# A change to a kernel

A Trainium2 kernel in Tile. Each change is traced through the code before it is run; then its result is given, and at the end why.

## The inputs

From the reference program:

~~~python
D_MODEL = 1024
BATCH = 1
SEQ = 512
DEPTH = 2
GRID_W = 64
CTX_LEN = 256
EPS = 1e-6
ATT_HEADS = 6
ATT_KV_HEADS = 2
HEAD_DIM = 64
ATT_W = ATT_HEADS * HEAD_DIM
KV_W = ATT_KV_HEADS * HEAD_DIM
ROPE_AXIS_DIM = HEAD_DIM // 2
ROPE_THETA = 10000.0
Q_BLOCK = 128
SSD_HEADS = 6
SSD_HEAD_DIM = 64
SSD_W = SSD_HEADS * SSD_HEAD_DIM
SSD_GROUPS = 2
SSD_STATE = 64
SSD_CONV = 3
SSD_CHUNK = 128
SSD_CONV_CH = SSD_W + 2 * SSD_GROUPS * SSD_STATE
HY_W = 256
HY_ORDER = 2
HY_SHORT = 3
HY_BANDS = 16
HY_POS_DIM = 1 + 2 * HY_BANDS
HY_FILTER_HID = 64
HY_FAST_DECAY = 0.3
HY_SLOW_DECAY = 1.5
HY_TARGET = 1e-2
MIX_W = ATT_W + SSD_W + HY_W
D_IN = ATT_W + 2 * KV_W + SSD_W + SSD_CONV_CH + 2 * SSD_HEADS + (HY_ORDER + 1) * HY_W
N_EXPERTS = 16
N_GROUPS = 4
EXPERTS_PER_GROUP = N_EXPERTS // N_GROUPS
GROUP_SCORE_TOPK = 2
TOP_K = 2
D_FF = 256
kernel_name = 'hybrid_ssd_hyena_gqa_moe_prefix_dit'
~~~

The reference program's inputs, by name, type and shape:

~~~text
x: float32 [1, 512, 1024]
c: float32 [1, 1024]
ctx: float32 [1, 256, 1024]
c_ctx: float32 [1024]
w_mod: float32 [2, 1024, 6144]
b_mod: float32 [2, 6144]
g_mix: float32 [2, 1024]
g_ffn: float32 [2, 1024]
w_in: float32 [2, 1024, 2444]
q_norm: float32 [2, 64]
k_norm: float32 [2, 64]
ssd_conv_w: float32 [2, 3, 640]
ssd_conv_b: float32 [2, 640]
ssd_dt_bias: float32 [2, 2, 6]
ssd_a_log: float32 [2, 2, 6]
ssd_d: float32 [2, 6]
ssd_norm: float32 [2, 384]
hy_conv_w: float32 [2, 3, 768]
hy_conv_b: float32 [2, 768]
hy_w1: float32 [2, 33, 64]
hy_b1: float32 [2, 64]
hy_freq: float32 [2, 64]
hy_w2: float32 [2, 64, 64]
hy_b2: float32 [2, 64]
hy_w3: float32 [2, 64, 1024]
hy_bias: float32 [2, 2, 256]
w_out: float32 [2, 1024, 1024]
w_router: float32 [1024, 16]
router_bias: float32 [16]
w_gate: float32 [2, 16, 1024, 256]
w_up: float32 [2, 16, 1024, 256]
w_down: float32 [2, 16, 256, 1024]
g_final: float32 [1024]
~~~

## The kernel

This version passes the check below. Parts that the changes do not touch are left out, as marked.

~~~python
import math
from contextlib import ExitStack
import numpy as np
import concourse.bass as bass
import concourse.tile as tile
from concourse import mybir
F32 = mybir.dt.float32
F32R = mybir.dt.float32r
BF16 = mybir.dt.bfloat16
I32 = mybir.dt.int32
AF = mybir.ActivationFunctionType
OP = mybir.AluOpType
AX = mybir.AxisListType
P = 128
D = 1024
NLAT = 512
NCTX = 256
NT = NLAT + NCTX
TL = NLAT // P
TA = NT // P
DEPTH = 2
EPS = 1e-6
NE = 16
HD = 64
MAGIC = 12582912.0
COL_HY, COL_XBC, COL_Z, COL_Q, COL_KV, COL_DT = 1676, 1024, 640, 0, 384, 1664
WI_HY, WI_XBC, WI_Z = 0, 6 * 1024, 11 * 1024
WI_Q = 14 * 1024
WI_KV = WI_Q + 8 * 384
WI_N = WI_KV + 8 * 268
C_ID, C_TF, C_TB, C_TS, C_ONE = 0, 128, 256, 384, 512
C_COS, C_SIN = 640, 768
C_I16, C_R16 = 896, 912
C_G4, C_R4 = 928, 932
C_ETH = 936
C_GM = 952
C_OV = C_GM
C_IO = C_OV + 16
C_TK = C_IO + P
C_TI = C_TK + TA
C_G2 = C_TI + 36
C_N = C_G2 + 6
V_C = 0
V_L = 16
VL_GM, VL_GF, VL_BM, VL_XW, VL_XB, VL_HW, VL_HB, VL_SN, VL_SD = 0, 8, 16, 64, 79, 84, 102, 108, 111
VL_N = 114
R_Q, R_K, R_DTB, R_AL = 0, 64, 128, 140
RL_N = 152
R_RB = DEPTH * RL_N
R_N = R_RB + NE
RE, HE = 8, 12
PW = (0.7, 1.5)
RW = (0.5, 0.5)
FW = (1, 1, 2)
NS = 1
KD = (6, 2)
NPE = (6, 3)
def tile_kernel(tc, I, out, dbg=None):
    nc = tc.nc
    es = ExitStack()
    ACT, DVE, POOL, PE, SP = nc.scalar, nc.vector, nc.gpsimd, nc.tensor, nc.sync
    const = es.enter_context(tc.tile_pool(name="const", bufs=1))
    sm = es.enter_context(tc.tile_pool(name="sm", bufs=3))
    psum = es.enter_context(tc.tile_pool(name="psum", bufs=5, space=bass.MemoryType.PSUM))
    turn = [0]
    def bank(dt=F32, kind="a"):
        if kind is None:
            turn[0] += 1
            kind = "aababaab"[turn[0] % 8]
        return psum.tile([P, 512], dt, name="bank", tag=kind, bufs=5 if kind == "a" else 3)
    def dump(name, ap):
        if dbg is not None and name in dbg:
            SP.dma_start(dbg[name], ap)
    def f(ap):
        return ap.bitcast(F32)
    vec = const.tile([P, V_L + DEPTH * VL_N], F32, name="vec")
    SP.dma_start(vec, I["vec"])
    cst = const.tile([P, C_N], F32, name="cst")
    SP.dma_start(cst, I["cst"])
    row = const.tile([P, R_N], F32, name="row")
    wr = const.tile([P, 8, 32], F32, name="wr")
    ident = cst[:, C_ID:C_ID + P]
    identr = const.tile([P, P], F32R, name="identr")
    ACT.copy(identr, ident)
    trib = const.tile([P, 2, P], BF16, name="trib")
    DVE.tensor_copy(trib[:, 0], cst[:, C_TS:C_TS + P])
    DVE.tensor_copy(trib[:, 1], cst[:, C_ONE:C_ONE + P])
    eps = const.tile([P, 1], F32, name="eps")
# ... lines 89 to 95 left out
    kd[0, 1] = tc.dram_tile([2, 1, P, 1024], F32, name="kd0c")
    ar = [tc.dram_tile([TA * 12, P], F32, name=f"ar{l}") for l in range(DEPTH)]
    def lv(l, o, n=1):
        return vec[:, V_L + l * VL_N + o:V_L + l * VL_N + o + n]
    def split(pool, src, hi, lo, lo_eng=None):
        ACT.copy(hi, src)
        (lo_eng or DVE).tensor_sub(lo, src, f(hi))
    def split_in(pool, nm, n, src, raws, his, lo_eng=None):
        raw = pool.tile([P, n], F32, name=f"r{nm}", tag=f"r{nm}", bufs=raws)
        w = src.shape[-1]
        SP.dma_start(raw[:, 0:w], src)
        hi = pool.tile([P, n], F32R, name=f"h{nm}", tag=f"h{nm}", bufs=his)
        lo = pool.tile([P, n], F32R, name=f"l{nm}", tag=f"l{nm}", bufs=his)
        split(pool, raw[:, 0:w], hi[:, 0:w], lo[:, 0:w], lo_eng)
        return hi, lo
    def mm3(o, lh, ll, rh, rl, start, stop):
        PE.matmul(o, lh, rh, start=start, stop=False)
        PE.matmul(o, lh, rl, start=False, stop=False)
        PE.matmul(o, ll, rh, start=False, stop=stop)
    c32 = const.tile([P, 8, 32], F32, name="c32")
# ... lines 116 to 118 left out
    mcol = [const.tile([P, 48, 2], F32, name=f"mcol{l}") for l in range(DEPTH)]
    def adaln(l, c0, c1, wp, mb=6):
        for ch in range(c0, c1):
            ps = bank(kind="b")
            for h in range(4):
                raw = wp.tile([P, 2, 256], F32, name="mraw", tag="mraw", bufs=mb)
                SP.dma_start(raw, I["wm"][l, :, ch, h])
                for j in range(2):
                    k = 2 * (h % 2) + j
                    PE.matmul(ps[32 * k:32 * k + 32, 0:256], c32[:, 2 * h + j], raw[:, j], start=(h < 2),
                              stop=(h >= 2))
            ms = sm.tile([P, 256], F32, name="ms", bufs=1)
            DVE.tensor_copy(ms, ps[:, 0:256])
            pt = bank(kind="b")
            for j in range(2):
                PE.transpose(pt[:, P * j:P * j + P], ms[:, j * P:(j + 1) * P], ident)
            DVE.tensor_reduce(mcol[l][:, 2 * ch:2 * ch + 2, :],
                              pt[:, 0:256].rearrange("p (j k v) -> p j v k", j=2, k=4)[:, :, 0:2], axis=AX.X,
                              op=OP.add)
# ... lines 138 to 140 left out
    ab = [const.tile([P, 2, 2, 8], F32, name=f"ab{l}") for l in range(DEPTH)]
    def affine(l, which):
        g = lv(l, VL_GM if which == 0 else VL_GF, 8)
        s0 = 8 if which == 0 else 32
        for v in range(2):
            DVE.scalar_tensor_tensor(ab[l][:, which, v], mcol[l][:, s0:s0 + 8, v], 1.0, g, OP.add, OP.mult)
    def bcast(dst, col):
        for h in range(2):
            ps = bank(kind=None)
            for k in range(4):
                PE.transpose(ps[:, k * P:(k + 1) * P], col(4 * h + k).to_broadcast([P, P]), ident)
            (ACT.copy if h else DVE.tensor_copy)(dst[:, 512 * h:512 * h + 512], ps)
    def sine(dst, ps, n, rows, b, fr, pool):
        a = pool.tile([P, 512], F32, name="sina", tag="s512", bufs=6)
        k = pool.tile([P, 512], F32, name="sink", tag="s512", bufs=6)
        a, k = a[0:rows, 0:n], k[0:rows, 0:n]
        DVE.tensor_scalar(a, ps, b, fr, OP.add, OP.mult)
        DVE.tensor_scalar(k, a, 1.0 / (2 * math.pi), MAGIC, OP.mult, OP.add)
        DVE.tensor_scalar(k, k, -MAGIC, None, OP.add)
        DVE.scalar_tensor_tensor(a, k, -6.28125, a, OP.mult, OP.add)
        DVE.scalar_tensor_tensor(a, k, -(2 * math.pi - 6.28125), a, OP.mult, OP.add)
        DVE.tensor_scalar(a, a, 3.1415925, -3.1415925, OP.min, OP.max)
        ACT.activation(dst, a, AF.Sin)
    def load_dft(pool, c, apart=False):
        n = 2 if c == 0 else 1
        fh = pool.tile([P, n, 4, n * P], F32R, name=f"fh{c}", tag=f"fh{c if apart else 0}")
        fl = pool.tile([P, n, 4, n * P], F32R, name=f"fl{c}", tag=f"fl{c if apart else 0}")
        nm = "dftl" if c == 0 else "dftc"
        POOL.dma_start(fh.rearrange("p a b c -> p (a b c)"), I[nm][0])
        POOL.dma_start(fl.rearrange("p a b c -> p (a b c)"), I[nm][1])
        return fh, fl
    def load_inv(pool, c):
        n = 2 if c == 0 else 1
        gh = pool.tile([P, n, 2, n * P], F32R, name="gh", tag="gh")
        gl = pool.tile([P, n, 2, n * P], F32R, name="gl", tag="gl")
        nm = "invl" if c == 0 else "invc"
        POOL.dma_start(gh.rearrange("p a b c -> p (a b c)"), I[nm][0])
        POOL.dma_start(gl.rearrange("p a b c -> p (a b c)"), I[nm][1])
        return gh, gl
    def filters(pool):
        w1 = pool.tile([33, DEPTH, 64], F32, name="w1")
        w2 = pool.tile([64, DEPTH, P], F32, name="w2")
        hv = pool.tile([P, DEPTH, 3], F32, name="hv")
        ft = pool.tile([33, 768], F32, name="ft")
# ... lines 185 to 189 left out
        win = pool.tile([P, 6, 256], F32, name="win")
        dft = {}
        for l in range(DEPTH):
            cs = (0, 1) if l == 0 else (0,)
            bias = pool.tile([1, 512], F32, name="bias")
            SP.dma_start(bias, I["hy_bias"][l])
            w3 = pool.tile([P, 1024], F32, name="w3", tag="K", bufs=2)
# ... lines 197 to 200 left out
            for c in cs:
                L = 512 if c == 0 else 256
# ... lines 203 to 205 left out
                h1 = pool.tile([64, 512], F32, name="h1", tag="s512", bufs=6)
# ... lines 207 to 210 left out
                h2 = pool.tile([P, 512], F32, name="h2", tag="s512", bufs=6)
                sine(h2[:, 0:L], ps[:, 0:L], L, P, hv[:, l, 1:2], hv[:, l, 2:3], pool)
                hs[c] = pool.tile([P, 512], F32R, name=f"hs{c}")
# ... lines 214 to 216 left out
            wsd = pool.tile([P, 2, 512], F32, name="wsd", tag="K", bufs=2)
            POOL.tensor_add(wsd[:, 0], w3[:, 0:512], w3[:, 512:1024])
            POOL.tensor_sub(wsd[:, 1], w3[:, 0:512], w3[:, 512:1024])
            w3h = pool.tile([P, 2, 512], F32R, name="w3h")
            w3l = pool.tile([P, 2, 512], F32R, name="w3l")
            split(pool, wsd, w3h, w3l, POOL)
            yield
            for c in cs:
                n = 2 if c == 0 else 1
                L = n * 256
# ... lines 227 to 229 left out
                for o in range(2):
                    SDh = pool.tile([P, 4, 2, 256], F32R, name="SDh")
                    SDl = pool.tile([P, 4, 2, 256], F32R, name="SDl")
                    for i in range(2 * n):
# ... lines 234 to 239 left out
                        sd = pool.tile([P, 2, 256], F32, name="sd", tag="s512", bufs=6)
# ... lines 241 to 250 left out
                    for kt in range(n):
                        K = pool.tile([P, 4, 256], F32, name="K", tag="K", bufs=2)
                        for s in range(2):
# ... lines 254 to 261 left out
                            ot = pool.tile([P, 256], F32, name="ot", bufs=2)
# ... lines 263 to 270 left out
    def rstd_of(xt, scr):
        ss = sm.tile([P, 1], F32, name="ss")
        ACT.activation(scr, xt, AF.Square, accum_out=ss)
        rs = sm.tile([P, 1], F32, name="rs")
        ACT.activation(rs, ss, AF.Sqrt, bias=eps, scale=1.0 / D)
        DVE.reciprocal(rs, rs)
        return rs
    def to_features(l, v, xn, pool, hh, hl):
        n = len(xn) * P
        for k in range(8):
            ps = bank(kind=None)
            for t in range(len(xn)):
                PE.transpose(ps[:, t * P:(t + 1) * P], xn[t][:, k * P:(k + 1) * P], ident)
            hf = pool.tile([P, 512], F32, name="hf", bufs=2)
            DVE.tensor_scalar(hf[:, 0:n], ps[:, 0:n], ab[l][:, 0, v, k:k + 1], mcol[l][:, k, v:v + 1],
                              OP.mult, OP.add)
            s = slice(v * NLAT, v * NLAT + n)
            ACT.copy(hh[:, k, s], hf[:, 0:n])
            POOL.tensor_sub(hl[:, k, s], hf[:, 0:n], f(hh[:, k, s]))
    def norm1(pool, hh, hl):
        for v, t0, nt in ((0, 0, TL), (1, TL, TA - TL)):
            xn = []
            for t in range(nt):
                xt = pool.tile([P, D], F32, name="xt", bufs=2)
                SP.dma_start(xt, I["xin"][(t0 + t) * P:(t0 + t + 1) * P])
                xs = pool.tile([P, D], F32, name="xs", bufs=4)
# ... lines 297 to 301 left out
            yield
    def wload(wp, l, off, n, nm="w", raws=2, his=2):
        return split_in(wp, nm, 1072, I["wi"][l, :, off:off + n], raws, his)
    def proj_feat(wp, l, off, hh, hl, use, filler=None):
        wh, wl = wload(wp, l, off, 1024)
        for c, t0, n in ((0, 0, NLAT), (1, NLAT, NCTX)):
            if not use[c]:
                continue
            ps = bank(kind="b")
            for k in range(8):
                if filler and c == 0 and k in (0, 4):
                    filler(1)
                s = slice(k * P, (k + 1) * P)
                mm3(ps[:, 0:n], wh[:, s], wl[:, s], hh[:, k, t0:t0 + n], hl[:, k, t0:t0 + n], k == 0, k == 7)
            yield c, ps[:, 0:n], n
    def conv(dst, ps, n, w, b):
        ACT.activation(dst, ps, AF.Identity, bias=b, scale=w[:, 1:2])
        DVE.scalar_tensor_tensor(dst[:, 1:n], ps[:, 0:n - 1], w[:, 0:1], dst[:, 1:n], OP.mult, OP.add)
        DVE.scalar_tensor_tensor(dst[:, 0:n - 1], ps[:, 1:n], w[:, 2:3], dst[:, 0:n - 1], OP.mult, OP.add)
    def to_tokens(src, n, cb, par, ps):
        for jt in range(n):
            PE.transpose(ps[:, jt * P:(jt + 1) * P], src[:, par + jt * 256:par + jt * 256 + 255:2], ident)
    def hy_proj(l, wp, hh, hl, pool, u, filler):
        use = (True, l == 0)
        for c in range(2 if l == 0 else 1):
            n = 2 if c == 0 else 1
            u[c] = (pool.tile([P, 2, n, 256], F32R, name=f"zh{c}"), pool.tile([P, 2, n, 256], F32R, name=f"zl{c}"),
                    pool.tile([P, 2, n, 256], F32, name=f"x1{c}"), pool.tile([P, 2, n * 256], F32, name=f"x2{c}"))
        for b in range(6):
            cb = b % 2
            for c, ps, m in proj_feat(wp, l, WI_HY + b * 1024, hh, hl, use, filler):
# ... lines 333 to 340 left out
                d = wp.tile([P, 512], F32, name="ud", tag="ud", bufs=2)
# ... lines 342 to 356 left out
    def hy_conv(l, c, u, pool, mix, t0):
        n = 2 if c == 0 else 1
        W = n * 256
# ... lines 360 to 362 left out
        for o in range(2):
            yh = pool.tile([P, 2, 4, 256], F32R, name="yh", tag="yh")
            yl = pool.tile([P, 2, 4, 256], F32R, name="yl", tag="yl")
            for kt in range(n):
                K = pool.tile([P, 4, 256], F32, name="Kt", tag="Kt")
                SP.dma_start(K.rearrange("p a b -> p (a b)"), kd[l, c][o, kt])
                Z = pool.tile([P, 4, 256], F32, name="Z", tag="Z")
                for s in range(2):
# ... lines 371 to 377 left out
                    ot = pool.tile([P, 256], F32, name="zo", tag="zo", bufs=2)
# ... lines 379 to 384 left out
                t2 = pool.tile([P, 2, 256], F32, name="t2", tag="t2")
                t3 = pool.tile([P, 2, 256], F32, name="t3", tag="t3")
# ... lines 387 to 401 left out
            def inv_mat(par, kt, s):
                if par == 0:
                    return gh[:, kt, s], gl[:, kt, s]
                return fh[:, kt, 2 * s + 1], fl[:, kt, 2 * s + 1]
# ... lines 406 to 422 left out
            for par in range(2):
# ... lines 424 to 431 left out
                zz = pool.tile([P, 512], F32, name="zz", tag="zz", bufs=2)
# ... lines 433 to 440 left out
            if o == 1:
                for cb in range(2):
# ... lines 443 to 445 left out
                    DVE.tensor_mul(mix[:, cb, t0:t0 + 256].rearrange("p (j q) -> p q j", q=2),
                                   ps[:, 0:256].rearrange("p (q j) -> p q j", q=2),
                                   x2[:, cb].rearrange("p (j q) -> p q j", q=2))
    def ssd_proj(l, wp, hh, hl, xb, filler):
        for b in range(5):
            for c, ps, n in proj_feat(wp, l, WI_XBC + b * 1024, hh, hl, (True, l == 0 or b < 4), filler):
                s = slice(0, NLAT) if c == 0 else slice(NLAT, NT)
                conv(xb[:, b, s], ps, n, lv(l, VL_XW + 3 * b, 3), lv(l, VL_XB + b))
            yield
    def z_proj(l, wp, hh, hl, z, filler):
        for b in range(3):
            for c, ps, n in proj_feat(wp, l, WI_Z + b * 1024, hh, hl, (True, l == 0), filler):
                s = slice(0, NLAT) if c == 0 else slice(NLAT, NT)
                ACT.copy(z[:, b, s], ps)
            yield
    def ssd_coef(l, dtr, pool):
        n12 = [P, TA, 12]
        rl = l * RL_N
        x = pool.tile(n12, F32, name="dx")
        DVE.tensor_add(x, dtr, row[:, rl + R_DTB:rl + R_DTB + 12].unsqueeze(1).to_broadcast(n12))
        e = pool.tile(n12, F32, name="de")
        DVE.scalar_tensor_tensor(e, x, -1.0, x, OP.mult, OP.min)
        ACT.activation(e, e, AF.Exp)
        v = pool.tile(n12, F32, name="dv")
        DVE.tensor_scalar(v, e, 1.0, None, OP.add)
        d = pool.tile(n12, F32, name="dd")
        DVE.tensor_scalar(d, v, 1.0, None, OP.subtract)
        m = pool.tile(n12, F32, name="dm")
# ... lines 474 to 481 left out
        dt = pool.tile(n12, F32, name="dt")
        DVE.scalar_tensor_tensor(dt, x, 0.0, v, OP.max, OP.add)
        a = pool.tile([P, 12], F32, name="da")
        ACT.activation(a, row[:, rl + R_AL:rl + R_AL + 12], AF.Exp)
        dA = pool.tile(n12, F32, name="dA")
# ... lines 487 to 493 left out
        ac = pool.tile(n12, F32, name="ac")
        for g in range(2):
            ACT.copy(ac[:, :, 6 * g:6 * g + 6], av[:, g])
        tot = pool.tile(n12, F32, name="tot")
        ACT.copy(tot, tv)
        ea = pool.tile(n12, F32, name="ea")
        ACT.activation(ea, ac, AF.Exp)
        we = pool.tile(n12, F32, name="we")
# ... lines 502 to 504 left out
        dec = pool.tile(n12, F32, name="dec")
        ACT.activation(dec, tot, AF.Exp)
        ld = pool.tile(n12, F32, name="ld")
# ... lines 508 to 511 left out
    def ssd_states(l, xb, dtr, pool):
# ... lines 513 to 518 left out
        at = pool.tile([72, P], F32, name="act")
        ACT.copy(at, ps[0:72, 0:P])
        SP.dma_start(ar[l], at)
        xt = pool.tile([P, TA, 384], F32, name="xtok")
        ct = pool.tile([P, TA, P], F32, name="ctok")
        full = list(range(TL)) + ([4, 5] if l == 0 else [])
        H = {c: pool.tile([P, 6, HD], F32, name=f"H{c}") for c in range(TA)}
        orders = ([4, 5, 0, 1, 2, 3], [5, 4, 3, 2, 1, 0])
        rows = (slice(0, 64), slice(64, 128))
        for i, c in enumerate([4, 5, 0, 3, 1, 2]):
# ... lines 529 to 533 left out
            bt = pool.tile([P, P], F32, name="bt", bufs=2)
            DVE.tensor_copy(bt, ps[:, 384:512])
            xw = pool.tile([P, 2, 6, HD], F32, name="xw", tag="ce", bufs=2)
# ... lines 537 to 553 left out
        hx = pool.tile([P, 2, 6, HD], F32, name="hx", tag="ce", bufs=2)[:, 0]
# ... lines 555 to 561 left out
    def ssd(l, xb, z, st, pool, mix):
        n = NT if l == 0 else NLAT
        xt, ct, H, ld, ea = st
# ... lines 565 to 568 left out
        for c in full:
            s = slice(c * P, (c + 1) * P)
            G = pool.tile([P, 12, P], F32, name="G", bufs=2)
# ... lines 572 to 579 left out
            W = G[:, 0:6]
# ... lines 581 to 588 left out
            ce = pool.tile([P, 6, 2, HD], F32, name="ce", tag="ce", bufs=2)
# ... lines 590 to 594 left out
            cT = pool.tile([P, 6, P], F32, name="cT")
# ... lines 596 to 615 left out
        nt = len(full)
        ps = bank()
        for c in full:
            s = slice(c * P, (c + 1) * P)
            sq = pool.tile([P, 3, P], F32, name="sq", tag="ce", bufs=2)
# ... lines 621 to 624 left out
        rs = pool.tile([P, 2 * TA], F32, name="rsg")
# ... lines 626 to 637 left out
    def qkv(l, wp, hh, hl, qr, dtr, vt):
# ... lines 639 to 650 left out
        for b in range(3):
            for c, ps, n in proj_feat(wp, l, WI_Q + b * 1024, hh, hl, (True, l == 0)):
                d = wp.tile([P, 512], F32, name="qd", tag="ud", bufs=2)
# ... lines 654 to 660 left out
    def rotate(l, qr, pool, QT, KT):
        rl = l * RL_N
        tab = {}
        for nm, o in (("q", R_Q), ("k", R_K)):
            g = row[:, rl + o:rl + o + HD]
            gc = pool.tile([P, TL, HD], F32, name=f"gc{nm}")
            gs = pool.tile([P, TL, HD], F32, name=f"gs{nm}")
# ... lines 668 to 679 left out
        ss = pool.tile([P, TA, 8], F32, name="qss")
        if l:
            POOL.memset(ss, 1.0)
        for t in range(TA):
            lo, h0 = (0, 0) if t < nq else (384, 6)
            sq = pool.tile([P, 8, HD], F32, name="qsq", tag="qn", bufs=2)
# ... lines 686 to 690 left out
        for t in range(TA):
            h0 = 0 if t < nq else 6
            nh = 8 - h0
            qn = pool.tile([P, 8, HD], F32, name="qn", tag="qn", bufs=2)
            DVE.tensor_mul(qn[:, h0:8], qr[:, t, 64 * h0:512].rearrange("p (h d) -> p h d", d=HD),
                           ss[:, t, h0:8].unsqueeze(2).to_broadcast([P, nh, HD]))
            qf = pool.tile([P, 8, HD], F32, name="qf")
            for nm, a, b in (("q", 0, 6), ("k", 6, 8)):
# ... lines 699 to 702 left out
                if t < TL:
                    DVE.tensor_mul(qf[:, a:b], qn[:, a:b], gc[:, t].unsqueeze(1).to_broadcast([P, m, HD]))
                    rt = pool.tile([P, 6, HD], F32, name="rt")
# ... lines 706 to 711 left out
            qs = pool.tile([P, 6, 2, HD], F32R, name="qs")
            ks = pool.tile([P, 2, 2, 2, HD], F32R, name="ks")
# ... lines 714 to 734 left out
    def attention(l, QT, KT, vt, pool, mix):
        def scores(h, q0, nqt, k0, nkt):
# ... lines 737 to 739 left out
            for i in range(nqt):
# ... lines 741 to 748 left out
                mx = sm.tile([P, 2], F32, name="mx", bufs=4)
# ... lines 750 to 755 left out
                pt = pool.tile([P, 768], F32, name="pt", bufs=5)
                su = sm.tile([P, 2], F32, name="su", bufs=4)
# ... lines 758 to 766 left out
        def head(h, q0, nqt, k0, nkt):
# ... lines 768 to 771 left out
            for kt in range(nkt):
# ... lines 773 to 775 left out
                ph = pool.tile([P, 512], F32, name="ph", bufs=2)
# ... lines 777 to 789 left out
    def out_proj(l, wp, mix, pool, lg):
        nt = TA if l == 0 else TL
# ... lines 792 to 795 left out
        src = I["xin"] if l == 0 else xd
        bc = {}
        def gates(v):
            bc[v] = [pool.tile([P, D], F32, name=f"{nm}{v}") for nm in ("G1", "A2", "B2")]
            bcast(bc[v][0], lambda k: mcol[l][:, 16 + k, v:v + 1])
            bcast(bc[v][1], lambda k: ab[l][:, 1, v, k:k + 1])
            bcast(bc[v][2], lambda k: mcol[l][:, 24 + k, v:v + 1])
        def first(t):
            G1, A2, B2 = bc[0 if t < TL else 1]
            s = slice(t * P, (t + 1) * P)
            mh = pool.tile([P, 8, P], F32R, name="mh", bufs=2)
            ml = pool.tile([P, 8, P], F32R, name="ml", bufs=2)
# ... lines 808 to 810 left out
            xt = pool.tile([P, D], F32, name="ox", bufs=2)
            SP.dma_start(xt, src[s])
            for half in range(2):
# ... lines 814 to 819 left out
                tm = pool.tile([P, 512], F32, name="otm", bufs=2)
# ... lines 821 to 823 left out
            h2 = pool.tile([P, D], F32, name="h2", bufs=2)
# ... lines 825 to 829 left out
        def second(t, h2):
            hT = pool.tile([P, 8, P], F32, name="h2T")
# ... lines 832 to 839 left out
            lt = sm.tile([P, P], F32, name="lt", bufs=2)
# ... lines 841 to 855 left out
    def route(l, nt, lg, pool):
        sh = [P, nt, NE]
        sel = pool.tile(sh, F32, name="sel")
        DVE.tensor_add(sel, lg, row[:, R_RB:R_RB + NE].unsqueeze(1).to_broadcast(sh))
        s4 = sel.rearrange("p t (g e) -> p (t g) e", e=4)
        pr = pool.tile([P, nt * 4, 6], F32, name="pr")
# ... lines 862 to 864 left out
        grp = pool.tile([P, nt, 4], F32, name="grp")
        DVE.tensor_reduce(grp.rearrange("p t g -> p (t g)"), pr, axis=AX.X, op=OP.max)
        def first_max(x, n, rev, nm):
            mx = pool.tile([P, nt], F32, name=f"mx{nm}")
            DVE.tensor_reduce(mx, x, axis=AX.X, op=OP.max)
            eq = pool.tile([P, nt, n], F32, name=f"eq{nm}")
            DVE.tensor_tensor(eq, x, mx.unsqueeze(2).to_broadcast([P, nt, n]), OP.is_equal)
            rv = cst[:, rev:rev + n].unsqueeze(1).to_broadcast([P, nt, n])
            DVE.tensor_mul(eq, eq, rv)
            DVE.tensor_reduce(mx, eq, axis=AX.X, op=OP.max)
            DVE.tensor_tensor(eq, mx.unsqueeze(2).to_broadcast([P, nt, n]), rv, OP.is_equal)
            return eq
        og = first_max(grp, 4, C_R4, "g")
        mk = pool.tile(sh, F32, name="mk")
        DVE.tensor_scalar(mk.rearrange("p t (g e) -> p t g e", e=4),
                          og.unsqueeze(3).to_broadcast([P, nt, 4, 4]), 1.0, 1e30, OP.subtract, OP.mult)
        sm1 = pool.tile(sh, F32, name="sm1")
        DVE.tensor_add(sm1, sel, mk)
        o1 = first_max(sm1, NE, C_R16, "a")
        DVE.scalar_tensor_tensor(sm1, o1, -3e30, sm1, OP.mult, OP.add)
        o2 = first_max(sm1, NE, C_R16, "b")
        wt = pool.tile([P, 3, nt], F32, name="wt")
        tp = pool.tile(sh, F32, name="tp")
# ... lines 888 to 894 left out
        oh = pool.tile(sh, BF16, name="oh")
# ... lines 896 to 901 left out
        base = pool.tile([P, nt + 1, NE], F32, name="base")
# ... lines 903 to 907 left out
        r = pool.tile(sh, F32, name="r")
        DVE.tensor_add(r, base[:, 0:nt], rk.rearrange("p (t e) -> p t e", t=nt))
        ge = pool.tile([P, NE, 6], F32, name="ge")
        DVE.tensor_tensor(ge, cnt.unsqueeze(2).to_broadcast([P, NE, 6]),
                          cst[:, C_ETH:C_ETH + 6].unsqueeze(1).to_broadcast([P, NE, 6]), OP.is_gt)
        ov = pool.tile([P, NE], F32, name="ov")
        DVE.tensor_reduce(ov, ge, axis=AX.X, op=OP.add)
        on = pool.tile([P, NE], F32, name="on")
# ... lines 916 to 918 left out
        cf = pool.tile([P, nr], F32, name="cf")
        DVE.tensor_tensor_scan(cf, on[:, 0:nr], fl, 0.0, OP.mult, OP.add)
        pos = pool.tile([P, NE], F32, name="pos")
# ... lines 922 to 925 left out
        df = pool.tile([P, nr], F32, name="df")
# ... lines 927 to 929 left out
        eq = pool.tile([P, nr, nr], F32, name="eqr")
# ... lines 931 to 933 left out
        er = pool.tile([P, nr], F32, name="er")
        DVE.tensor_reduce(er, eq, axis=AX.X, op=OP.add)
        eri = pool.tile([P, nr], I32, name="eri")
        DVE.tensor_copy(eri, er)
        db = pool.tile([P, NE], F32, name="db")
# ... lines 939 to 941 left out
        oi = pool.tile([P, NE], F32, name="oi")
        DVE.tensor_tensor_scan(oi, on, ov, 0.0, OP.mult, OP.add)
        ob = pool.tile([P, NE], F32, name="ob")
        DVE.tensor_sub(ob, oi, ov)
        DVE.tensor_sub(ob, ob, db)
        d = pool.tile([P, NE], F32, name="dlt")
# ... lines 948 to 951 left out
        l1 = pool.tile(sh, F32, name="l1")
        DVE.tensor_scalar(l1, r, 128.0, -128.0 * 15, OP.is_lt, OP.mult)
        l2 = pool.tile(sh, F32, name="l2")
# ... lines 955 to 959 left out
        sl = pool.tile([P, 2, nt], F32, name="sl")
# ... lines 961 to 966 left out
        gt = pool.tile([P, ns, ntile + 1], F32, name="gt")
        DVE.tensor_tensor(gt, sf.unsqueeze(2).to_broadcast([P, ns, ntile + 1]),
                          cst[:, C_TI:C_TI + ntile + 1].unsqueeze(1).to_broadcast([P, ns, ntile + 1]), OP.is_ge)
        ix = pool.tile([P, ns], F32, name="ix")
        DVE.tensor_reduce(ix, gt, axis=AX.X, op=OP.add)
        DVE.tensor_scalar(ix, ix, -1.0, -128.0, OP.add, OP.mult)
        DVE.tensor_add(ix, ix, sf)
        os_ = pool.tile([P, ns, P], BF16, name="os")
        DVE.tensor_tensor(os_, ix.unsqueeze(2).to_broadcast([P, ns, P]),
                          cst[:, C_IO:C_IO + P].unsqueeze(1).to_broadcast([P, ns, P]), OP.is_equal)
        gp = pool.tile([P, ns, 2, ntile], BF16, name="gp")
# ... lines 978 to 987 left out
        tf = pool.tile([P, 2, ntile], F32, name="tf")
        DVE.tensor_copy(tf.rearrange("p a i -> p (a i)"), ps[:, 0:2 * ntile])
        tk = pool.tile([P, ntile], I32, name="tk")
        mark = DVE.tensor_add(tk, tf[:, 0], tf[:, 1])
        g3 = pool.tile([P, ns, 3, ntile], BF16, name="g3")
        wr_ = pool.tile([P, ns], F32, name="wrest")
        wf = wt[:, 0:2].rearrange("p j t -> p (j t)")
        for a in range(3):
            wb = pool.tile([P, ns], BF16, name=f"wb{a}")
# ... lines 997 to 1004 left out
        ws = pool.tile([P, ntile], F32, name="wsl")
        DVE.tensor_reduce(ws, ps[:, 0:3 * ntile].rearrange("p (a i) -> p i a", a=3), axis=AX.X, op=OP.add)
        si = pool.tile([P, 2, nt], I32, name="si")
        DVE.tensor_copy(si, sl)
        cm = pool.tile([P, nov, NE], F32, name="cm")
        DVE.tensor_tensor(cm, oi.unsqueeze(1).to_broadcast([P, nov, NE]),
                          cst[:, C_OV:C_OV + nov].unsqueeze(2).to_broadcast([P, nov, NE]), OP.is_le)
        eo = pool.tile([P, nov], F32, name="eo")
        DVE.tensor_reduce(eo, cm, axis=AX.X, op=OP.add)
        DVE.tensor_scalar(eo, eo, 15.0, None, OP.min)
        ei = pool.tile([P, nov + 1], I32, name="ei")
        DVE.tensor_copy(ei[:, 0:nov], eo)
        DVE.tensor_copy(ei[:, nov:nov + 1], oi[:, NE - 1:NE])
        return tk, si, ws, eri, ei, nov, mark
    def expert_weights(l, e, wp, n_pool=2):
        for j in range(6):
            src = (I["we"][l, e, :, j] if isinstance(e, int)
                   else I["we"][l, bass.ds(e, 1), :, j].rearrange("o p f -> p (o f)"))
            yield split_in(wp, "e", 1024, src, RE, HE, POOL if j >= 6 - n_pool else None)
    def expert_in(i, w, gen, tk, pool):
        xg = pool.tile([P, D], F32, name="xg", bufs=2)
        POOL.indirect_dma_start(out=xg, out_offset=None, in_=hd,
                                in_offset=bass.IndirectOffsetOnAxis(ap=tk[:, i:i + 1], axis=0))
        w.extend(gen)
        xh = pool.tile([P, 8, P], F32R, name="xh", bufs=2)
        xl = pool.tile([P, 8, P], F32R, name="xl", bufs=2)
        for a in range(2):
            ps = bank(kind=None)
            for j in range(4):
                PE.transpose(ps[:, j * P:(j + 1) * P], xg[:, (4 * a + j) * P:(4 * a + j + 1) * P], ident)
            o = slice(4 * a, 4 * a + 4)
            ACT.copy(xh[:, o].rearrange("p a b -> p (a b)"), ps)
            DVE.tensor_sub(xl[:, o].rearrange("p a b -> p (a b)"), ps, f(xh[:, o]).rearrange("p a b -> p (a b)"))
        return i, w, xh, xl, bank(kind=None)
    def expert_up(st, k0, k1, pool):
        i, w, xh, xl, ps = st
        for k in range(k0, k1):
            wh, wl = w[k // 2]
            ws = slice((k % 2) * 512, (k % 2 + 1) * 512)
            mm3(ps, xh[:, k], xl[:, k], wh[:, ws], wl[:, ws], k == 0, k == 7)
        if k1 < 8:
            return None
        g = pool.tile([P, 256], F32, name="g", bufs=2)
        ACT.activation(g, ps[:, 0:256], AF.Silu)
        DVE.tensor_mul(g, g, ps[:, 256:512])
        return g
    def expert_mid(g, pool):
        ps = bank(kind=None)
        for j in range(2):
            PE.transpose(ps[:, j * P:(j + 1) * P], g[:, j * P:(j + 1) * P], ident)
        gh = pool.tile([P, 2, P], F32R, name="gh2", bufs=2)
        gl = pool.tile([P, 2, P], F32R, name="gl2", bufs=2)
        ACT.copy(gh.rearrange("p a b -> p (a b)"), ps[:, 0:256])
        DVE.tensor_sub(gl.rearrange("p a b -> p (a b)"), ps[:, 0:256], f(gh).rearrange("p a b -> p (a b)"))
        return gh, gl
    def expert_down(st, gh, gl, pool, ws, gate):
        i, w = st[0], st[1]
        y = pool.tile([P, D], F32, name="y", bufs=2)
        for half in range(2):
            ps = bank(kind=None)
            hs = slice(512 * half, 512 * half + 512)
            for k in range(2):
                wh, wl = w[4 + k]
                mm3(ps, gh[:, k], gl[:, k], wh[:, hs], wl[:, hs], k == 0, k == 1)
            if gate is not None:
                DVE.scalar_tensor_tensor(y[:, hs], ps, ws[:, i:i + 1], gate[:, hs], OP.mult, OP.mult)
            elif half:
                ACT.activation(y[:, hs], ps, AF.Copy, scale=ws[:, i:i + 1])
            else:
                DVE.tensor_scalar(y[:, hs], ps, ws[:, i:i + 1], None, OP.mult)
        ACT.dma_start(ybuf[i * P:(i + 1) * P], y)
    def experts(l, jobs, tk, ws, gate, wp, pool, mark=None):
        last = None
        for n, (tiles, e) in enumerate(jobs):
            if not isinstance(e, int):
                e = SP.value_load(e, min_val=0, max_val=NE - 1)
            early = mark is not None and n < 2
            gen = expert_weights(l, e, wp, NPE[n] if early else 2)
            with tc.issue_after(mark.ins) if early else ExitStack():
                w = list(gen) if early else [next(gen)]
            for i in tiles:
                st = expert_in(i, w, gen, tk, pool)
                expert_up(st, 0, 4, pool)
                if last:
                    mid = expert_mid(last[1], pool)
                g = expert_up(st, 4, 8, pool)
                if last:
                    expert_down(last[0], *mid, pool, ws, gate)
                last = st, g
        expert_down(last[0], *expert_mid(last[1], pool), pool, ws, gate)
    def stream(l, nt, order, pool):
        xt = [pool.tile([P, D], F32, name=f"xf{t}") for t in range(nt)]
        G2 = {}
        if l == 0:
            for v in range(2):
                G2[v] = pool.tile([P, D], F32, name=f"G2_{v}")
                bcast(G2[v], lambda k: mcol[l][:, 40 + k, v:v + 1])
        for t in order:
            SP.dma_start(xt[t], xd[t * P:(t + 1) * P])
        return xt, G2
    def combine(l, order, si, xt, G2, pool, hh=None, hl=None):
        if l:
            gf = pool.tile([P, D], F32, name="gf")
            SP.dma_start(gf, I["g_final"].to_broadcast([P, D]))
        for t in order:
            s = slice(t * P, (t + 1) * P)
            ya = pool.tile([P, D], F32, name="ya", bufs=len(order))
            yb = pool.tile([P, D], F32, name="yb", bufs=len(order))
            for j, y in ((0, ya), (1, yb)):
                POOL.indirect_dma_start(out=y, out_offset=None, in_=ybuf,
                                        in_offset=bass.IndirectOffsetOnAxis(ap=si[:, j, t:t + 1], axis=0))
            if l:
                DVE.tensor_add(xt[t], xt[t], ya)
                DVE.tensor_add(xt[t], xt[t], yb)
            else:
                DVE.tensor_add(ya, ya, yb)
                DVE.tensor_mul(ya, ya, G2[0 if t < TL else 1])
                DVE.tensor_add(xt[t], xt[t], ya)
            rs = rstd_of(xt[t], yb)
            if l == 0:
                SP.dma_start(xd[s], xt[t])
                ACT.activation(xt[t], xt[t], AF.Copy, scale=rs)
                if t == TL - 1:
                    to_features(1, 0, xt[0:TL], pool, hh, hl)
                elif t == TA - 1:
                    to_features(1, 1, xt[TL:TA], pool, hh, hl)
            else:
                DVE.scalar_tensor_tensor(yb, xt[t], rs, gf, OP.mult, OP.mult)
                SP.dma_start(out[s], yb)
    def opened(name, bufs=1, side="left"):
        g = tc.tile_pool(name=name, bufs=bufs, side=side, reuse_waits="tile")
        return g.__enter__(), lambda: g.__exit__(None, None, None)
    def weave(*gens, stop=None):
        live, got, due = list(range(len(gens))), None, [0.0] * len(gens)
        while live:
            for i in list(live):
                due[i] += gens[i][1]
                while due[i] >= 1:
                    due[i] -= 1
                    try:
                        got = next(gens[i][0]) or got
                    except StopIteration:
                        live.remove(i)
# ... lines 1148 to 1151 left out
    for l in range(DEPTH):
        nt = TA if l == 0 else TL
        nq = 2 if l == 0 else 1
        if l == 0:
            mxa, close_mxa = opened("mxa", side="right")
            md, close_md = opened("mod", side="right")
            hp, close_hp = opened("hT", side="right")
            hh = hp.tile([P, 8, NT], F32R, name="hh")
            hl = hp.tile([P, 8, NT], F32R, name="hl")
        mixa = mxa.tile([P, 3, NT], F32, name="mixa")
        vp, close_vp = opened("vt")
        vt = vp.tile([P, TA, 2, HD], F32, name="vt")
        dtr = vp.tile([P, TA, 12], F32, name="dtr")
# ... lines 1165 to 1168 left out
            def shifts():
                for c in range(8):
                    adaln(0, c, c + 1, mp)
                    yield
# ... lines 1173 to 1182 left out
        wp, close_wp = opened("win", 2, side="right")
        qp, close_qp = opened("qr", side="right")
        qr = qp.tile([P, TA, 512], F32, name="qr")
# ... lines 1186 to 1192 left out
        QT = ak.tile([P, 6, NT], F32R, name="QT")
        KT = ak.tile([P, 2, 2, NT], F32R, name="KT")
        rp, close_rp = opened("rot")
        fill = iter([(0, c) for c in range(8, 24)] + [(1, c) for c in range(24)] if l == 0 else [])
        def filler(n):
            for _ in range(n):
                for m, c0 in fill:
                    adaln(m, c0, c0 + 1, md, 3)
                    break
        u = {}
        xb = xp.tile([P, 5, NT], F32, name="xb")
        def projections():
            yield from ssd_proj(l, wp, hh, hl, xb, filler)
            yield from hy_proj(l, wp, hh, hl, hy0, u, filler)
# ... lines 1207 to 1211 left out
        if l == 0:
            zt = am.tile([P, 256], F32, name="zt")
# ... lines 1214 to 1221 left out
        z = zp.tile([P, 3, NT], F32, name="z")
# ... lines 1223 to 1227 left out
        mixs = mx2.tile([P, 3, NT], F32, name="mixs")
        mixh = mx2.tile([P, 2, NT], F32, name="mixh")
        hy, close_hy = opened("hy", side="right")
        def convolutions():
            for c in range(nq):
                for _ in hy_conv(l, c, u[c], hy, mixh, 0 if c == 0 else NLAT):
                    filler(1)
                    yield
        weave((ssd(l, xb, z, st, sp, mixs), 1), (convolutions(), 1))
        if l == 0:
# ... lines 1238 to 1240 left out
            affine(1, 1)
        dump(f"mcol{l}", mcol[l])
        close_hy()
        close_sp()
# ... lines 1245 to 1247 left out
        close_vp()
        for nm, m, k0 in (("a", mixa, 0), ("s", mixs, 3), ("h", mixh, 6)):
            dump(f"mix{nm}{l}", m if l == 0 else m[:, :, 0:NLAT])
        lp, close_lp = opened("lgp")
        lg = lp.tile([P, nt, NE], F32, name="lg")
        wp, close_wp = opened("wo", 4, side="right")
        op, close_op = opened("op", side="right")
        out_proj(l, wp, ((mixa, 0, 3), (mixs, 3, 6), (mixh, 6, 8)), op, lg)
        close_op()
# ... lines 1257 to 1261 left out
        dump(f"lg{l}", lg)
        rt, close_rt = opened("rt", 1)
        gate = None
        if l:
            gate = rt.tile([P, D], F32, name="gate")
            bcast(gate, lambda k: mcol[l][:, 40 + k, 0:1])
        wp, close_wp = opened("w8", 4, side="right")
        mo, close_mo = opened("moe", side="right")
        tk, si, ws, eri, ei, nov, mark = route(l, nt, lg, rt)
        cuts = (0, 2, 5, 8, 11) if l == 0 else (0, 2, 4, 7)
        K = KD[l]
        def further(o0, o1):
            return [([NE + K + o], ei[0:1, o:o + 1]) for o in range(o0, o1)]
        def place(q):
            return [q] + ([NE + q] if q < K else []), q if q < NS else eri[0:1, q - NS:q - NS + 1]
        order = [x for p in zip(range(K), range(K, NE)) for x in p] + list(range(2 * K, NE))
        experts(l, [place(q) for q in order], tk, ws, gate, wp, mo, mark)
        nv = nc.values_load(ei[0:1, nov:nov + 1], min_val=0, max_val=nov)
        for o0, o1 in zip(cuts, cuts[1:]):
            with tc.If(nv > o0):
                experts(l, further(o0, o1), tk, ws, gate, wp, mo)
        close_mo()
        close_wp()
        if l == 0:
            mxa, close_mxa = opened("mxa", side="right")
            hp, close_hp = opened("hT", side="right")
            hh = hp.tile([P, 8, NT], F32R, name="hh")
            hl = hp.tile([P, 8, NT], F32R, name="hl")
        co, close_co = opened("co")
        order = [4, 5, 0, 1, 2, 3][-nt:]
        xt, G2 = stream(l, nt, order, co)
        combine(l, order, si, xt, G2, co, hh, hl)
        close_co()
        close_rt()
        close_lp()
    es.close()
_OUTS = [((1, NLAT, D), "float32")]
def _hi(x):
    u = np.ascontiguousarray(x, np.float32).view(np.uint32).astype(np.uint64)
    r = ((u + 0x7FF + ((u >> 12) & 1)) >> 12) << 12
    return r.astype(np.uint32).view(np.float32)
def _split(x):
    h = _hi(x.astype(np.float32))
    return np.stack([h, _hi((x - h.astype(np.float64)).astype(np.float32))])
def _constants():
# ... lines 1307 to 1315 left out
    ang = np.concatenate([(t // 64).astype(np.float32)[:, None] * inv, (t % 64).astype(np.float32)[:, None] * inv], -1)
    ang = ang.astype(np.float32).reshape(TL, P, 32).transpose(1, 0, 2).reshape(P, 128).astype(np.float64)
    c[:, C_COS:C_COS + 128] = np.cos(ang)
    c[:, C_SIN:C_SIN + 128] = np.sin(ang)
# ... lines 1320 to 1332 left out
    for nm, L in (("l", NLAT), ("c", NCTX)):
# ... lines 1334 to 1336 left out
        F = np.zeros((4, L // 2, L // 2))
# ... lines 1338 to 1353 left out
        order = np.concatenate([np.arange(0, L, 2), np.arange(1, L, 2)])
# ... lines 1355 to 1367 left out
    def blk(c0, n):
        return wk[..., c0:c0 + n].transpose(0, 2, 1, 3).reshape(2, P, 8 * n)
# ... lines 1370 to 1382 left out
    def col(x):
        return np.asarray(x).reshape(-1, P).T
# ... lines 1385 to 1405 left out
def kernel(**inputs):
# ... lines 1407 to 1412 left out
    for name, a in _layout(inputs).items():
        arrays[f"in_{name}_dram"] = a
        aps[name] = nc.dram_tensor(f"in_{name}_dram", a.shape, _mybir.dt.from_np(a.dtype), kind="ExternalInput").ap()
    outs = []
    for i, (shape, dtype) in enumerate(_OUTS):
        dt = _mybir.dt.from_np(np.dtype(dtype))
        outs.append(nc.dram_tensor(f"out_{i}_dram", shape, dt, kind="ExternalOutput").ap())
# ... lines 1420 to 1424 left out
~~~

## The check

Each version is built for the chip and then run in the instruction-level simulator with its race detector on. The run must end, and the outputs must be finite and agree with the reference within bounds. A version can fail by a data race, a semaphore race, a deadlock, NaN or inf, wrong values, a read of memory that it has not written, or a refusal by the build. The simulator fills memory that was never written with NaN and refuses most reads of bytes that still belong to an earlier tile. Tile gives a tile its slot at its first write; tiles of one tag take their slots in the order in which the code first writes them, while other ready work may be reordered; a deadlock over slots is found when the kernel is built. The race detector takes semaphore waits and drains, with what follows from them, as order. Queue order serves between TensorE's matmuls and transposes, except in the row-tile case below; on another engine it does not order a compute instruction's write after an earlier compute instruction's read, whatever the distance. It also counts as data races, when nothing orders them, two engines on one PSUM bank and 32-partition quadrant, reads included; two matmuls from different row tiles of one tiling mode into one bank and quadrant; and two Pool instructions in which different Q7 cores both read or both write the same 16 partitions, the cores being counted from each operand's start partition. A wait on an engine's compute instruction covers its earlier compute instructions. Most reads of SBUF or PSUM bytes last written under another tensor's name are refused, padding included.

## Change 1, to the kernel above

~~~diff
--- before.py
+++ after.py
@@ -48,7 +48,7 @@
 RL_N = 152
 R_RB = DEPTH * RL_N
 R_N = R_RB + NE
-RE, HE = 8, 12
+RE, HE = 6, 12
 PW = (0.7, 1.5)
 RW = (0.5, 0.5)
 FW = (1, 1, 2)
@@ -100,8 +100,8 @@
     def split(pool, src, hi, lo, lo_eng=None):
         ACT.copy(hi, src)
         (lo_eng or DVE).tensor_sub(lo, src, f(hi))
-    def split_in(pool, nm, n, src, raws, his, lo_eng=None):
-        raw = pool.tile([P, n], F32, name=f"r{nm}", tag=f"r{nm}", bufs=raws)
+    def split_in(pool, nm, n, src, raws, his, lo_eng=None, raw_pool=None, raw_tag=None):
+        raw = (raw_pool or pool).tile([P, n], F32, name=f"r{nm}", tag=raw_tag or f"r{nm}", bufs=raws)
         w = src.shape[-1]
         SP.dma_start(raw[:, 0:w], src)
         hi = pool.tile([P, n], F32R, name=f"h{nm}", tag=f"h{nm}", bufs=his)
@@ -1016,11 +1016,11 @@
         DVE.tensor_copy(ei[:, 0:nov], eo)
         DVE.tensor_copy(ei[:, nov:nov + 1], oi[:, NE - 1:NE])
         return tk, si, ws, eri, ei, nov, mark
-    def expert_weights(l, e, wp, n_pool=2):
+    def expert_weights(l, e, wp, n_pool, tag, bufs):
         for j in range(6):
             src = (I["we"][l, e, :, j] if isinstance(e, int)
                    else I["we"][l, bass.ds(e, 1), :, j].rearrange("o p f -> p (o f)"))
-            yield split_in(wp, "e", 1024, src, RE, HE, POOL if j >= 6 - n_pool else None)
+            yield split_in(wp[1], "e", 1024, src, bufs, HE, POOL if j >= 6 - n_pool else None, wp[0], tag)
     def expert_in(i, w, gen, tk, pool):
         xg = pool.tile([P, D], F32, name="xg", bufs=2)
         POOL.indirect_dma_start(out=xg, out_offset=None, in_=hd,
@@ -1079,7 +1079,7 @@
             if not isinstance(e, int):
                 e = SP.value_load(e, min_val=0, max_val=NE - 1)
             early = mark is not None and n < 2
-            gen = expert_weights(l, e, wp, NPE[n] if early else 2)
+            gen = expert_weights(l, e, wp, NPE[n] if early else 2, *("re", RE) if mark else ("rx", 2))
             with tc.issue_after(mark.ins) if early else ExitStack():
                 w = list(gen) if early else [next(gen)]
             for i in tiles:
@@ -1092,20 +1092,13 @@
                     expert_down(last[0], *mid, pool, ws, gate)
                 last = st, g
         expert_down(last[0], *expert_mid(last[1], pool), pool, ws, gate)
-    def stream(l, nt, order, pool):
-        xt = [pool.tile([P, D], F32, name=f"xf{t}") for t in range(nt)]
-        G2 = {}
-        if l == 0:
-            for v in range(2):
-                G2[v] = pool.tile([P, D], F32, name=f"G2_{v}")
-                bcast(G2[v], lambda k: mcol[l][:, 40 + k, v:v + 1])
+    def stream(order, pool):
+        xt = {}
         for t in order:
+            xt[t] = pool.tile([P, D], F32, name="xf", tag="re", bufs=RE)
             SP.dma_start(xt[t], xd[t * P:(t + 1) * P])
-        return xt, G2
-    def combine(l, order, si, xt, G2, pool, hh=None, hl=None):
-        if l:
-            gf = pool.tile([P, D], F32, name="gf")
-            SP.dma_start(gf, I["g_final"].to_broadcast([P, D]))
+        return xt
+    def combine(l, order, si, xt, gate, pool, hh=None, hl=None):
         for t in order:
             s = slice(t * P, (t + 1) * P)
             ya = pool.tile([P, D], F32, name="ya", bufs=len(order))
@@ -1118,18 +1111,18 @@
                 DVE.tensor_add(xt[t], xt[t], yb)
             else:
                 DVE.tensor_add(ya, ya, yb)
-                DVE.tensor_mul(ya, ya, G2[0 if t < TL else 1])
+                DVE.tensor_mul(ya, ya, gate[0 if t < TL else 1])
                 DVE.tensor_add(xt[t], xt[t], ya)
             rs = rstd_of(xt[t], yb)
             if l == 0:
                 SP.dma_start(xd[s], xt[t])
                 ACT.activation(xt[t], xt[t], AF.Copy, scale=rs)
                 if t == TL - 1:
-                    to_features(1, 0, xt[0:TL], pool, hh, hl)
+                    to_features(1, 0, [xt[i] for i in range(TL)], pool, hh, hl)
                 elif t == TA - 1:
-                    to_features(1, 1, xt[TL:TA], pool, hh, hl)
+                    to_features(1, 1, [xt[i] for i in range(TL, TA)], pool, hh, hl)
             else:
-                DVE.scalar_tensor_tensor(yb, xt[t], rs, gf, OP.mult, OP.mult)
+                DVE.scalar_tensor_tensor(yb, xt[t], rs, gate[1], OP.mult, OP.mult)
                 SP.dma_start(out[s], yb)
     def opened(name, bufs=1, side="left"):
         g = tc.tile_pool(name=name, bufs=bufs, side=side, reuse_waits="tile")
@@ -1261,10 +1254,12 @@
         close_mxa()
         dump(f"lg{l}", lg)
         rt, close_rt = opened("rt", 1)
-        gate = None
+        gate = [rt.tile([P, D], F32, name=f"G2_{v}") for v in range(2)]
+        for v in range(2 - l):
+            bcast(gate[v], lambda k: mcol[l][:, 40 + k, v:v + 1])
         if l:
-            gate = rt.tile([P, D], F32, name="gate")
-            bcast(gate, lambda k: mcol[l][:, 40 + k, 0:1])
+            SP.dma_start(gate[1], I["g_final"].to_broadcast([P, D]))
+        wr8, close_wr8 = opened("w8r")
         wp, close_wp = opened("w8", 4, side="right")
         mo, close_mo = opened("moe", side="right")
         tk, si, ws, eri, ei, nov, mark = route(l, nt, lg, rt)
@@ -1275,11 +1270,16 @@
         def place(q):
             return [q] + ([NE + q] if q < K else []), q if q < NS else eri[0:1, q - NS:q - NS + 1]
         order = [x for p in zip(range(K), range(K, NE)) for x in p] + list(range(2 * K, NE))
-        experts(l, [place(q) for q in order], tk, ws, gate, wp, mo, mark)
+        experts(l, [place(q) for q in order], tk, ws, gate[0] if l else None, (wr8, wp), mo, mark)
+        order = [4, 5, 0, 1, 2, 3][-nt:]
+        xt = stream(order, wr8)
         nv = nc.values_load(ei[0:1, nov:nov + 1], min_val=0, max_val=nov)
-        for o0, o1 in zip(cuts, cuts[1:]):
-            with tc.If(nv > o0):
-                experts(l, further(o0, o1), tk, ws, gate, wp, mo)
+        def rest(j):
+            if j + 1 < len(cuts):
+                with tc.If(nv > cuts[j]):
+                    experts(l, further(cuts[j], cuts[j + 1]), tk, ws, gate[0] if l else None, (wr8, wp), mo)
+                    rest(j + 1)
+        rest(0)
         close_mo()
         close_wp()
         if l == 0:
@@ -1288,10 +1288,9 @@
             hh = hp.tile([P, 8, NT], F32R, name="hh")
             hl = hp.tile([P, 8, NT], F32R, name="hl")
         co, close_co = opened("co")
-        order = [4, 5, 0, 1, 2, 3][-nt:]
-        xt, G2 = stream(l, nt, order, co)
-        combine(l, order, si, xt, G2, co, hh, hl)
+        combine(l, order, si, xt, gate, co, hh, hl)
         close_co()
+        close_wr8()
         close_rt()
         close_lp()
     es.close()
~~~

### Trace

1. Hunks in order.
 - `RE` goes from 8 to 6.
 - `split_in` gains `raw_pool` and `raw_tag`.
 - `expert_weights` gains `tag` and `bufs`, and reads `wp[0]` for raw tiles and `wp[1]` for hi/lo tiles.
 - `experts` passes `("re", RE)` or `("rx", 2)` according to `mark`.
 - `stream` keeps only the x tiles, as a dict under tag `re`. `combine` takes a `gate` list and drops `gf`.
 - The driver puts two [P, D] gates in `rt`, opens left pool `w8r`, moves `stream` ahead of the Ifs, nests the Ifs, and closes `w8r` after `co`.

2. Call forms. `*("re", RE) if mark else ("rx", 2)` unpacks the whole conditional, because a starred argument takes a full expression. The arguments therefore number six, matching `(l, e, wp, n_pool, tag, bufs)`. `split_in(wp[1], "e", 1024, src, bufs, HE, eng, wp[0], tag)` lands as pool, nm, n, src, raws, his, lo_eng, raw_pool, raw_tag. The other printed caller, `wload`, leaves both new arguments None and keeps its old pool and tag. Within the Ifs `experts` gets no `mark`, so the tag is `rx`. In the main call `mark` is the result of `DVE.tensor_add`, whose `.ins` is used; it is an instruction object and counts as true.

3. Raw slots, first trips at l = 0. `KD[0]` is 6, so the order is 0, 6, 1, 7, ...
 - Job 0 has e = 0 and takes six raw tiles, slots 0 to 5.
 - Job 1 has q = 6 and first does `SP.value_load` of `eri[0:1, 5:6]`, then six more raws that wait for slots 0 to 5.
 - Is there a ring? Job 0's slots are freed by `ACT.copy(hi, src)` and the `tensor_sub` on Pool, since `NPE[0]` is 6. Neither waits for `mark` through `issue_after`, which adds edges only for instructions on the engine of `mark`, DVE.
 - Job 1's three DVE subtractions do follow `mark`, but `mark` comes from `tf` in `route`, which reads no raw tile and has no printed SP work behind it. The chain runs one way.

4. Middle and last trips. Job 2 calls `next(gen)`; its hi tile needs the first of 12 slots, held by job 0's `w[0]`. The last reader of that tile is job 0's `expert_up`. Job 0's `w[4]` and `w[5]` are read by `expert_down` in job 1's first tile, also written before job 2's. `HE` is unchanged, so fewer raw slots only shorten the prefetch. Job 15's six raws are released by their splits, with nothing later required.

5. x tiles in tag `re`. At l = 0 six tiles xf for t = 4, 5, 0, 1, 2, 3 need six slots and all stay live until `combine`. Would a seventh `re` tile be asked for while they live? The overflow experts would have been one, but they write tag `rx` with two slots, whose raws die at their split. At l = 1 four tiles take four of six slots. Both users have shape [P, 1024] F32, and the DMA fills all 1024 columns under the new name before any read, so no stale bytes are read.

6. Data of the moved load. `stream` reads `xd`, which out_proj writes; the exact writing lines are left out, but the load was and is after that call. Between the new and old place stand only the overflow experts, which read `hd` and `we` and write `ybuf`. The next writer of `xd` is `SP.dma_start(xd[s], xt[t])` in `combine`, which reads the very tile the load of those rows filled, so it is ordered behind that load. Completion order between DMAs is not taken from the queue: Tile's tile dependency on `xt[t]` supplies a semaphore.

7. Nested Ifs. Cuts at l = 0 are 0, 2, 5, 8, 11. `rest(0)` tests nv > 0 and runs 0 and 1, then `rest(1)` tests nv > 2 and runs 2 to 4, and so on; `rest(4)` finds 5 < 5 false. With nv = 0 nothing runs. With nv = 3 the first two levels run. nv > 5 implies nv > 2, so the nested and sequential forms execute the same set. At l = 1 cuts 0, 2, 4, 7 give three levels. `experts` drains `last` before returning, so no tile of one level is read in the next. The `rx`, hi and lo slots are recycled from an outer level into an inner one, which runs only when the outer body has run.

8. Gates. At l = 0 `range(2 - l)` fills `gate[0]` and `gate[1]` from mcol columns 40 to 47 for v = 0 and 1; the lambda is consumed inside `bcast`, so `v` is current. Are those columns written? The same layer's old `bcast` into G2 ran later, so this needs a look: fill covers (0, 8..23), and chunk 20 to 23 writes columns 40 to 47. The drain of the rest near line 1238 is left out; 16 + 24 pieces precede layer 1 there, because `affine(1, 1)` already needs layer 1 columns and `fill` yields layer 0 first. At l = 1 only `gate[0]` is broadcast and `gate[1]` gets `g_final` by DMA. `experts` receives `gate[0]` there and None at l = 0, and `combine` reads `gate[1]` as the final gain at l = 1. All reads find a writer.

9. Combine indices. At t = 5, second in order, `[xt[4], xt[5]]` are both scaled. At t = 3, last, `[xt[0..3]]` are scaled too. `xt[t]` keys exist for every t in `order`, which is reassigned after its expert use.

10. Pool stacks. Left: lp, rt, w8r, co, closed as co, w8r, rt, lp. Right: w8, moe closed moe, w8, then mxa and hT. Both sides nest properly.

11. Space in the expert phase, l = 0, in bytes per partition.
 - Printed const tiles: about 10976. sm: about 2500. lg: 384.
 - route tiles with nt = 6, ns = 12, ntile = 16 + 6 + 11 = 33 and nov = 11: `os` 3072, `g3` about 2400, `gt` 1632, `gp` about 1600, the rest about 8900, near 17600 in all.
 - Gates: 8192. w8r: 6 × 4096 + 2 × 4096 = 32768. w8: 2 × 12 × 4096 = 98304.
 - moe: four double tiles at 8192, three at 2048, 38912.
 - Sum: about 209600, against about 208 KiB usable, leaving some 3 KiB.
 
 Growth over before is 8192. Tiles in left-out lines of route, const and sm are not counted; whether they exceed that margin is not shown, though the printed lines already account for the large ones. At l = 1 nt = 4 shrinks route and growth is only 4096, so that phase has more room.

12. Space in the combine phase, l = 0: 31400 for const, sm, lg and route, 8192 gates, 32768 w8r, ya and yb 49152, hf 4096, hT 49152, mixa 9216. That is near 184000, well inside.

13. Engine rules and PSUM. New operands are `gate[1]` and dict entries, all SBUF F32 as before. The bcast banks go through `bank(kind=None)` with the same tags and 8 banks in total. The early bcast changes only the turn count; every bank is freed by its copy.

14. Weighing. No certain fault was met. The riskiest new access is the x tiles sharing the `re` slots while overflow experts run; it is closed by `("rx", 2)` for the calls without `mark`. The remaining doubt is a build refusal from the narrow space margin in step 11, then the builder's treatment of nested Ifs. A pass is expected.

Verdict before the run: it passes the check (chance of passing: 83 in 100).

### Result

The version passed the check.

## Why change 1 passed

A near version deadlocked:

~~~text
DeadlockException: Deadlock detected!
Tile re_9250 (needed by I-9240, BassTileConditionalBlock from kernel.py::1279) is waiting for a slot of tag 're' (without tag= or offset=, a tile's tag is its name) of pool 'w8r' (bufs=8); only 6 of that tag's slots are held (by xf_9214, xf_9216, xf_9218, xf_9220, xf_9222, xf_9224), but this control-flow block can't start until as many are free as its body uses.
If the tiles on a line above must be live at the same time, raise bufs= for their tag or give some of them another tag.
  line 1419, in kernel: with _tile.TileContext(nc) as tc:
~~~

From that version to this one:

~~~diff
--- before.py
+++ after.py
@@ -49,5 +49,5 @@
 R_RB = DEPTH * RL_N
 R_N = R_RB + NE
-RE, HE = 8, 12
+RE, HE = 6, 12
 PW = (0.7, 1.5)
 RW = (0.5, 0.5)
@@ -101,6 +101,6 @@
         ACT.copy(hi, src)
         (lo_eng or DVE).tensor_sub(lo, src, f(hi))
-    def split_in(pool, nm, n, src, raws, his, lo_eng=None, raw_pool=None):
-        raw = (raw_pool or pool).tile([P, n], F32, name=f"r{nm}", tag=f"r{nm}", bufs=raws)
+    def split_in(pool, nm, n, src, raws, his, lo_eng=None, raw_pool=None, raw_tag=None):
+        raw = (raw_pool or pool).tile([P, n], F32, name=f"r{nm}", tag=raw_tag or f"r{nm}", bufs=raws)
         w = src.shape[-1]
         SP.dma_start(raw[:, 0:w], src)
@@ -1017,9 +1017,9 @@
         DVE.tensor_copy(ei[:, nov:nov + 1], oi[:, NE - 1:NE])
         return tk, si, ws, eri, ei, nov, mark
-    def expert_weights(l, e, wp, n_pool=2):
+    def expert_weights(l, e, wp, n_pool, tag, bufs):
         for j in range(6):
             src = (I["we"][l, e, :, j] if isinstance(e, int)
                    else I["we"][l, bass.ds(e, 1), :, j].rearrange("o p f -> p (o f)"))
-            yield split_in(wp[1], "e", 1024, src, RE, HE, POOL if j >= 6 - n_pool else None, wp[0])
+            yield split_in(wp[1], "e", 1024, src, bufs, HE, POOL if j >= 6 - n_pool else None, wp[0], tag)
     def expert_in(i, w, gen, tk, pool):
         xg = pool.tile([P, D], F32, name="xg", bufs=2)
@@ -1080,5 +1080,5 @@
                 e = SP.value_load(e, min_val=0, max_val=NE - 1)
             early = mark is not None and n < 2
-            gen = expert_weights(l, e, wp, NPE[n] if early else 2)
+            gen = expert_weights(l, e, wp, NPE[n] if early else 2, *("re", RE) if mark else ("rx", 2))
             with tc.issue_after(mark.ins) if early else ExitStack():
                 w = list(gen) if early else [next(gen)]
~~~

The weak point is `xt = stream(order, wr8)`, now ahead of the `tc.If` blocks. At l = 0 it puts six live `xf` tiles under tag `re`, and they stay held until `combine`, after the Ifs. With `RE` = 6 that fills the tag.

The overflow experts inside the Ifs still need raw weight tiles. `*("re", RE) if mark else ("rx", 2)` gives them tag `rx` with two slots of their own, since those calls pass no `mark`. No block then asks for an `re` slot, and each `rx` tile is released by its `split`.

The near version took its raws from tag `re` everywhere: `split_in(wp[1], "e", 1024, src, RE, HE, ..., wp[0])` with `tag=f"r{nm}"`. Its message names `re_9250`, `bufs=8`, and six slots held by `xf_9214` to `xf_9224`. Two slots were free, yet the block "can't start until as many are free as its body uses". The holders are released only after the block, so neither could move. The rule comes from the message: a control-flow block needs its slots free at entry, beyond those held across it. The build stopped, so nothing reached a chip.

The trace in hindsight. Step 5 decided it: it asked whether a further `re` tile is requested while the `xf` tiles live, and closed on tag `rx`. It did not know the entry rule for blocks, but separate tags satisfy it.

Step 3 holds: its "Neither waits for `mark`" speaks of job 0, whose copies are on ACT and whose subtractions `NPE[0]` = 6 puts on Pool. Job 1 has `NPE[1]` = 3, so three of its subtractions are on DVE and follow `mark`, as the step says.

Step 8 leaned on left-out lines for the drained `fill`, and step 11 on unprinted tiles. The pass settles space and nested Ifs for the build.

To carry over. When tiles are kept live across a Tile `If` and the body takes further tiles of their tag, check that the slots not held across it cover those further tiles, or give the body its own tag.
